# A change to a kernel

A Trainium2 kernel in Tile. Each change is traced through the code before it is run; then its result is given, and at the end why.

## The inputs

From the reference program:

~~~python
D_MODEL = 1024
BATCH = 1
SEQ = 1024
DEPTH = 1
ML_H = 4
ML_HD = D_MODEL // 8
ML_W = ML_H * ML_HD
ML_CONV = 4
ML_CHUNK = 64
ATT_H = 8
ATT_KV = 2
ATT_HD = 64
ATT_W = ATT_H * ATT_HD
WINDOW = 128
ATT_BLOCK = WINDOW
ROPE_THETA = 10000.0
MIX_W = ML_W + ATT_W
IN_COLS = 4 * ML_W + 2 * ML_H + ATT_W + 2 * ATT_KV * ATT_HD
D_FF = 2816
FFN_CONV = 3
N_MOD = 6
RMS_EPS = 1e-6
kernel_name = "hybrid_mlstm_swa_convffn_layer"
_drawn_inputs = setup_inputs
def setup_inputs(seed: int = 0) -> dict:
    key = jax.random.key(seed)
    ks = jax.random.split(key, 24)
    f32 = jnp.float32
    nrm = lambda k, shp, s: jax.random.normal(k, shp, f32) * s
    gain = lambda k, shp: 1.0 + 0.05 * jax.random.normal(k, shp, f32)
    L = DEPTH
    f_bias = jnp.linspace(3.0, 6.0, ML_H, dtype=f32)[None, :] + nrm(ks[7], (L, ML_H), 0.1)
    return {
        "x": nrm(ks[0], (BATCH, SEQ, D_MODEL), 1.0),
        "c": nrm(ks[1], (BATCH, D_MODEL), 1.0),
        "w_ada": nrm(ks[2], (L, D_MODEL, N_MOD * D_MODEL), 0.5 * D_MODEL ** -0.5),
        "b_ada": nrm(ks[3], (L, N_MOD * D_MODEL), 0.02),
        "pre_mix_g": gain(ks[4], (L, D_MODEL)),
        "w_in": nrm(ks[5], (L, D_MODEL, IN_COLS), D_MODEL ** -0.5),
        "ml_conv_w": nrm(ks[6], (L, ML_CONV, 2 * ML_W), ML_CONV ** -0.5),
        "ml_conv_b": nrm(ks[8], (L, 2 * ML_W), 0.02),
        "ml_i_b": nrm(ks[9], (L, ML_H), 0.1),
        "ml_f_b": f_bias,
        "ml_norm_g": gain(ks[10], (L, ML_H, ML_HD)),
        "attn_sinks": nrm(ks[11], (L, ATT_H), 1.0),
        "attn_norm_g": gain(ks[12], (L, ATT_W)),
        "w_out": nrm(ks[13], (L, MIX_W, D_MODEL), MIX_W ** -0.5),
        "post_mix_g": gain(ks[14], (L, D_MODEL)),
        "pre_ffn_g": gain(ks[15], (L, D_MODEL)),
        "w_up": nrm(ks[16], (L, D_MODEL, 2 * D_FF), D_MODEL ** -0.5),
        "ffn_conv_w": nrm(ks[17], (L, FFN_CONV, 2 * D_FF), FFN_CONV ** -0.5),
        "ffn_conv_b": nrm(ks[18], (L, 2 * D_FF), 0.02),
        "w_down": nrm(ks[19], (L, D_FF, D_MODEL), D_FF ** -0.5),
        "post_ffn_g": gain(ks[20], (L, D_MODEL)),
    }
def setup_inputs(seed=0):
    import zlib
    import numpy as np
    out = dict(_drawn_inputs(seed))
    spreads = {}
    factors = {'pre_mix_g': 3.941,
     'ml_conv_b': 64.0,
     'ml_i_b': 200.0,
     'ml_norm_g': 7.908,
     'attn_sinks': 22.9,
     'attn_norm_g': 4.366,
     'post_mix_g': 4.058,
     'pre_ffn_g': 2.942,
     'ffn_conv_b': 7.449,
     'post_ffn_g': 4.208}
    for name, (base, spread) in spreads.items():
        noise = np.random.default_rng([zlib.crc32(name.encode()), seed]).standard_normal(out[name].shape)
        drawn = base * np.exp(spread * noise) if base else spread * noise
        out[name] = __import__('jax').numpy.asarray(drawn.astype(out[name].dtype))
    for name, factor in factors.items():
        out[name] = (out[name] * factor).astype(out[name].dtype)
    return out
~~~

## The kernel

This version passes the check below. Parts that the changes do not touch are left out, as marked.

~~~python
import math
from contextlib import ExitStack
import numpy as np
import concourse.bass as bass
import concourse.tile as tile
from concourse import mybir
from concourse._compat import with_exitstack
F32 = mybir.dt.float32
F32R = mybir.dt.float32r
AF = mybir.ActivationFunctionType
ALU = mybir.AluOpType
AX = mybir.AxisListType
PSUM = bass.MemoryType.PSUM
DRAM = bass.MemoryType.DRAM
P = 128
D = 1024
S = 1024
NB = S // P
KD = D // P
ML_H = 4
HD = 128
ATT_H = 8
DFF = 2816
NFF = DFF // P
EPS = 1e-6
NEG = -1e30
C_BADA = 0
C_PREMIX = C_BADA + 48
C_PREFFN = C_PREMIX + 8
C_POSTMIX = C_PREFFN + 8
C_POSTFFN = C_POSTMIX + 8
C_MIXG = C_POSTFFN + 8
C_MLCW = C_MIXG + 8
C_MLCB = C_MLCW + 32
C_FCW = C_MLCB + 8
C_FCB = C_FCW + 3 * 2 * NFF
NCOL = C_FCB + 2 * NFF
K_ID = 0
K_COS = K_ID + 128
K_SIN = K_COS + 256
NCONST = K_SIN + 256
VG = 264
VW = HD + 2
ATT0 = ML_H * VW
MIXC = ATT0 + 512
# ... lines 46 to 62 left out
):
    nc = tc.nc
    V, A, G, T = nc.vector, nc.scalar, nc.gpsimd, nc.tensor
    def f(ap):
        return ap.bitcast(F32)
    def bc(ap, axis, shape):
        return ap.unsqueeze(axis).to_broadcast(shape)
    def split(hi, lo, src, eng=V):
        A.copy(hi, src)
        eng.tensor_tensor(lo, src, f(hi), op=ALU.subtract)
    def mm3(ps, lh, ll, rh, rl, first, last):
        T.matmul(ps, lh, rh, start=first, stop=False)
        T.matmul(ps, lh, rl, start=False, stop=False)
        T.matmul(ps, ll, rh, start=False, stop=last)
    def rstd_of(dst, ssq, n):
        G.tensor_scalar(dst, ssq, 1.0 / n, EPS, op0=ALU.mult, op1=ALU.add)
        G.tensor_tensor(dst, dst, neghalf[:, : dst.shape[1]], op=ALU.pow)
    cp = ctx.enter_context(tc.tile_pool(name="const", bufs=1))
    drp = ctx.enter_context(tc.tile_pool(name="scratch", bufs=1, space=DRAM))
    ident = cp.tile([P, P], F32, name="ident")
    cv = cp.tile([P, NCOL], F32, name="cv")
    rw = cp.tile([P, 16], F32, name="rw")
    ones = cp.tile([P, P], F32, name="ones")
    neghalf = cp.tile([P, 8], F32, name="neghalf")
    mod = cp.tile([P, 48], F32, name="mod")
    gains = cp.tile([P, 4, 8], F32, name="gains")
    nsink = cp.tile([P, 8], F32, name="nsink")
    g_mix, g_ffn, p_mix, p_ffn = (gains[:, i, :] for i in range(4))
    g_dram = drp.tile([2, D], F32, name="g_dram")
    u_dram = drp.tile([32, P], F32, name="u_dram")
    x1_dram = drp.tile([S, D], F32, name="x1_dram")
    hp = ctx.enter_context(tc.tile_pool(name="hT", bufs=1))
    mixp = ctx.enter_context(tc.tile_pool(name="mix", bufs=1))
    wp = ctx.enter_context(tc.tile_pool(name="w", bufs=1))
    px = ctx.enter_context(tc.tile_pool(name="psum_x", bufs=1, space=PSUM))
    adap = tc.alloc_tile_pool(name="ada", bufs=1, side="right")
    py = tc.alloc_tile_pool(name="psum_y", bufs=1, space=PSUM)
    mm = lambda name: px.tile([P, 512], F32, tag="mm", bufs=2, name=name)
    pB = lambda name: px.tile([P, 512], F32, tag="B", bufs=2, name=name)
    pA = lambda name: py.tile([P, 512], F32, tag="A", bufs=2, name=name)
    pC = lambda name: py.tile([P, 512], F32, tag="C", bufs=2, name=name)
    def block_tile(b, name):
        return mixp.tile([P, MIXC], F32, tag=f"mix{b}", name=name)
    def transposed_pair(i, name):
        return tuple(hp.tile([P, KD, 512], F32R, tag=f"{part}{i}", name=f"{name}{part}{i}") for part in ("hi", "lo"))
    def w_raw(name):
        return wp.tile([P, 4 * VG], F32, tag="raw", bufs=3, name=name)
    def w_pair(name):
        return tuple(wp.tile([P, 4 * VG], F32R, tag=part, bufs=3, name=f"{name}{part}") for part in ("hi", "lo"))
    def w_unit(src, w, name, engs=(V,), dst=None):
        raw = w_raw(f"{name}raw")
        nc.sync.dma_start(raw[:, :w], src)
        hi, lo = (dst or w_pair)(name)
        n = w // len(engs)
        for i, eng in enumerate(engs):
            s = slice(i * n, (i + 1) * n)
            split(hi[:, s], lo[:, s], raw[:, s], eng)
        return hi, lo
    cb = adap.tile([P, D], F32, name="cb")
    kp = tc.alloc_tile_pool(name="keys", bufs=1, side="right")
    khi = kp.tile([P, 2, S], F32R, name="khi")
    klo = kp.tile([P, 2, S], F32R, name="klo")
    G.memset(f(khi), 0.0)
    G.memset(f(klo), 0.0)
    ap0 = tc.alloc_tile_pool(name="start", bufs=1, side="right")
    xT = ap0.tile([P, KD, S], F32, name="xT")
    crow, cth = (ap0.tile([P, D], F32, tag=f"w{i}", name=n)[0:1, :] for i, n in enumerate(("crow", "cth")))
    nc.scalar.dma_start(crow, c)
    half = cp.tile([1, P], F32, name="half")
# ... lines 132 to 134 left out
    A.activation(cth, crow, AF.Tanh, scale=0.5)
    V.scalar_tensor_tensor(crow, cth, 1.0, crow, op0=ALU.add, op1=ALU.mult)
    for h in range(2):
        ps = mm(f"cb{h}")
        T.matmul(ps, half, crow[:, 512 * h : 512 * (h + 1)], start=True, stop=True)
        A.copy(cb[:, 512 * h : 512 * (h + 1)], ps)
    def ada_chunk(j, w, pool):
        nc.sync.dma_start(w, w_ada[j * P : (j + 1) * P, :])
        if pool:
            G.tensor_tensor(w, w, cb, op=ALU.mult)
            A.activation(w, w, AF.Copy, accum_out=mod[:, j : j + 1])
        else:
            V.scalar_tensor_tensor(w, w, 1.0, cb, op0=ALU.mult, op1=ALU.mult, accum_out=mod[:, j : j + 1])
    def mod_shift(part, k0, k1):
        s = slice(8 * part + k0, 8 * part + k1)
        V.tensor_tensor(mod[:, s], mod[:, s], cv[:, C_BADA + 8 * part + k0 : C_BADA + 8 * part + k1], op=ALU.add)
    def mod_gain(dst, part, base, k0, k1, plus):
        mod_shift(part, k0, k1)
        V.scalar_tensor_tensor(
            dst[:, k0:k1], mod[:, 8 * part + k0 : 8 * part + k1], plus,
            cv[:, base + k0 : base + k1], op0=ALU.add, op1=ALU.mult,
        )
    units = []
    NU = 22
    def ensure(n):
        while len(units) < min(n, NU):
            u = len(units)
            if u in (2, 3):
                units.append(w_unit(w_vg[u - 2], 4 * VG, f"w{u}"))
            else:
                units.append(w_unit(w_in[u if u < 2 else u - 2], 1024, f"w{u}", (G if u >= 10 else V,)))
    hT = [transposed_pair(i, "hT") for i in range(2)]
    ssq = cp.tile([P, NB], F32, name="ssq")
    rst = cp.tile([P, NB], F32, name="rst")
# ... lines 169 to 188 left out
    gb = cp.tile([P, KD], F32, name="gb")
    V.scalar_tensor_tensor(gb, cv[:, C_BADA + 8 : C_BADA + 16], 1.0, cv[:, C_PREMIX : C_PREMIX + 8], op0=ALU.add, op1=ALU.mult)
    def ada_tile(i, j):
        i = i if i < 10 else (i - 10) ^ 1
        if i < 2:
            return ap0.tile([P, D], F32, tag=f"w{i}", name=f"ada{j}")
        return block_tile(i - 2, f"ada{j}")[:, :D]
# ... lines 196 to 211 left out
    def ada_bg(n):
        for _ in range(n):
            j = ada_left.pop(0)
            ada_chunk(j, lp.tile([P, D], F32, tag="w", bufs=3, name=f"ada{j}"), False)
    def token_group(u, n, evac):
        (h0, l0), (h1, l1) = units[u], units[u + 1]
        uh = [h0[:, : 4 * n].rearrange("p (k n) -> p k n", k=4), h1[:, : 4 * n].rearrange("p (k n) -> p k n", k=4)]
        ul = [l0[:, : 4 * n].rearrange("p (k n) -> p k n", k=4), l1[:, : 4 * n].rearrange("p (k n) -> p k n", k=4)]
        for b in range(NB):
            hi, lo = hT[b // 4]
            ts = slice((b % 4) * P, (b % 4 + 1) * P)
            ps = mm(f"tg{u}_{b}")
            for k in range(KD):
                mm3(ps[:, :n], hi[:, k, ts], lo[:, k, ts], uh[k // 4][:, k % 4, :], ul[k // 4][:, k % 4, :], k == 0, k == KD - 1)
            evac(b, ps)
# ... lines 227 to 236 left out
    mix = [block_tile(b, f"mix{b}") for b in range(NB)]
    vscale = 0.25 / math.sqrt(HD)
    def mix_v(b):
        return mix[b][:, :ATT0].rearrange("p (h v) -> p h v", h=ML_H)
    def mix_chunk(b, k):
        return mix_v(b)[:, k, :HD] if k < ML_H else mix[b][:, ATT0 + (k - ML_H) * P : ATT0 + (k - ML_H + 1) * P]
    ap_ = tc.alloc_tile_pool(name="att", bufs=1, side="right")
    vat = ap_.tile([P, NB, P], F32, name="vat")
    trig = ap_.tile([P, 2, NB, 32], F32, name="trig")
    nc.scalar.dma_start(trig.rearrange("p t b f -> p (t b f)"), consts[:, K_COS:])
    cos, sin = trig[:, 0], trig[:, 1]
    gates = cp.tile([P, 64], F32, name="gates")
    def rope(dst, src, b, nh):
        cb_ = cos[:, b, :].unsqueeze(1).unsqueeze(1).to_broadcast([P, nh, 2, 32])
        sb_ = sin[:, b, :].unsqueeze(1).to_broadcast([P, nh, 32])
        ta = ap_.tile([P, 256], F32, tag="ra", bufs=2, name=f"ra{b}_{nh}")
        tb = ap_.tile([P, 256], F32, tag="rb", bufs=2, name=f"rb{b}_{nh}")
        ta = ta[:, : nh * 64].rearrange("p (h t f) -> p h t f", h=nh, t=2)
        tb = tb[:, : nh * 64].rearrange("p (h t f) -> p h t f", h=nh, t=2)
        V.tensor_tensor(ta, src, cb_, op=ALU.mult)
        V.tensor_tensor(tb[:, :, 0, :], src[:, :, 1, :], sb_, op=ALU.mult)
        V.tensor_tensor(tb[:, :, 1, :], src[:, :, 0, :], sb_, op=ALU.mult)
        G.tensor_tensor(dst[:, :, 0, :], ta[:, :, 0, :], tb[:, :, 0, :], op=ALU.subtract)
        G.tensor_tensor(dst[:, :, 1, :], ta[:, :, 1, :], tb[:, :, 1, :], op=ALU.add)
    def kv_evac(b, ps):
        kr = ap_.tile([P, 256], F32, tag="qr", bufs=2, name=f"kr{b}")
        rope(kr[:, :P].rearrange("p (h t f) -> p h t f", h=2, t=2),
             ps[:, :P].rearrange("p (h t f) -> p h t f", h=2, t=2), b, 2)
        A.copy(vat[:, b, :], ps[:, P : 2 * P])
        pk = pB(f"pk{b}")
        T.transpose(pk[:, :P], kr[:, :P], ident)
        ts = slice(b * P, (b + 1) * P)
        for g in range(2):
            r = slice(64 * g, 64 * g + 64)
            A.copy(khi[r, g, ts], pk[r, :P])
            V.tensor_tensor(klo[r, g, ts], pk[r, :P], f(khi[r, g, ts]), op=ALU.subtract)
    masks = ap_.tile([P, 2, P], F32, name="masks")
# ... lines 274 to 276 left out
    rsta = cp.tile([P, NB], F32, name="rsta")
    def att_front(gi, b, ps):
        qr = ap_.tile([P, 256], F32, tag="qr", bufs=2, name=f"qr{gi}_{b}")
# ... lines 280 to 284 left out
        qhi = ap_.tile([P, 256], F32R, tag="qhi", bufs=2, name=f"qhi{gi}_{b}")
        qlo = ap_.tile([P, 256], F32R, tag="qlo", bufs=2, name=f"qlo{gi}_{b}")
        A.activation(qhi, pq[:, :256], AF.Copy, scale=0.125)
        V.scalar_tensor_tensor(qlo, pq[:, :256], 0.125, f(qhi), op0=ALU.mult, op1=ALU.subtract)
        den = ap_.tile([P, 4], F32, tag="den", bufs=3, name=f"den{gi}_{b}")
        ngm = ap_.tile([P, 4], F32, tag="ngm", bufs=3, name=f"ngm{gi}_{b}")
        mx = ap_.tile([P, 4], F32, tag="mx", bufs=3, name=f"mx{gi}_{b}")
        es = ap_.tile([P, 4], F32, tag="es", bufs=3, name=f"es{gi}_{b}")
        sinks = rw[:, 8:16].rearrange("p (v j) -> p j v", v=2)[:, 2 * gi : 2 * gi + 2, :]
        nsk = nsink.rearrange("p (v j) -> p j v", v=2)[:, 2 * gi : 2 * gi + 2, :]
        sm = ap_.tile([P, 4, P], F32, tag="sm", bufs=3, name=f"sm{gi}_{b}")
        kn = P if b == 0 else 2 * P
        ks = slice((b + 1) * P - kn, (b + 1) * P)
        for i in range(2):
# ... lines 299 to 304 left out
            else:
                raw = ap_.tile([P, 2, 2 * P], F32, tag="sr", bufs=3, name=f"sr{gi}_{b}_{i}")
# ... lines 307 to 311 left out
        V.tensor_reduce(mx, sm, axis=AX.X, op=ALU.max)
# ... lines 313 to 317 left out
        V.tensor_tensor(den, den, es, op=ALU.add)
        V.reciprocal(den, den)
        return sm, den
    def att_back(gi, b, sm, den):
# ... lines 322 to 325 left out
        for m in range(2) if b else (1,):
            pT = ap_.tile([P, 4, P], F32, tag="pT", bufs=4, name=f"pT{gi}_{b}_{m}")
# ... lines 328 to 344 left out
        if gi == 1:
            sq = ap_.tile([P, 4, P], F32, tag="sm", bufs=3, name=f"asq{b}")
# ... lines 347 to 352 left out
    def v_group(u, p):
        def ev(b, ps):
            A.activation(mix_v(b)[:, 2 * p : 2 * p + 2, :HD], ps[:, :256].rearrange("p (h v) -> p h v", h=2), AF.Copy, scale=vscale)
            if p == 0:
                V.tensor_tensor(gates.rearrange("p (g b) -> p g b", g=8)[:, :, b], ps[:, 256:264], rw[:, 0:8], op=ALU.add)
            else:
                ada_bg(2)
        token_group(u, VG if p == 0 else 256, ev)
# ... lines 361 to 364 left out
    def att_group(u, gi):
        pending = []
        def ev(b, ps):
            pending.append((gi, b, *att_front(gi, b, ps)))
            if len(pending) > 1:
                att_back(*pending.pop(0))
        token_group(u, 256, ev)
        att_back(*pending.pop(0))
# ... lines 373 to 377 left out
    tA = gp.tile([P, 32], F32, name="lgA")
    tB = gp.tile([P, 32], F32, name="lgB")
    tC = gp.tile([P, 32], F32, name="lgC")
    V.scalar_tensor_tensor(tA, gf_, -1.0, gf_, op0=ALU.mult, op1=ALU.min)
    A.activation(tA, tA, AF.Exp)
    V.tensor_scalar(tB, tA, 2.0, None, op0=ALU.add)
    V.reciprocal(tB, tB)
    V.tensor_tensor(tA, tA, tB, op=ALU.mult)
    V.tensor_tensor(tB, tA, tA, op=ALU.mult)
# ... lines 387 to 389 left out
    V.scalar_tensor_tensor(tC, tC, 1.0, tA, op0=ALU.add, op1=ALU.mult)
    V.tensor_scalar(tA, gf_, 0.0, None, op0=ALU.min)
# ... lines 392 to 395 left out
    R = 32
    irow = gp.tile([R, P], F32, name="irow")
    brow = gp.tile([R, P], F32, name="brow")
    arow = gp.tile([R, P], F32, name="arow")
    crow = gp.tile([R, P], F32, name="crow")
    urow = gp.tile([R, P], F32, name="urow")
# ... lines 402 to 404 left out
    V.tensor_tensor(arow, irow, brow, op=ALU.subtract)
    V.tensor_tensor_scan(crow, arow, arow, NEG, op0=ALU.max, op1=ALU.max)
    t1 = gp.tile([R, R], F32, name="gt1")
    t2 = gp.tile([R, R], F32, name="gt2")
    t3 = gp.tile([R, R], F32, name="gt3")
    mrow = gp.tile([R, R], F32, name="mrow")
    mcol = gp.tile([R, R], F32, name="mcol")
# ... lines 412 to 426 left out
    V.tensor_tensor(brow, urow, brow, op=ALU.subtract)
# ... lines 428 to 430 left out
    A.activation(wrow, arow, AF.Exp, bias=urow[:, P - 1 : P])
# ... lines 432 to 435 left out
    gcol = cp.tile([P, 5, 32], F32, name="gcol")
# ... lines 437 to 446 left out
    lp = tc.alloc_tile_pool(name="ml", bufs=1, side="right")
    ensure(10)
    v_group(8, 1)
    def conv_chunk(u, ch, name):
        hi, lo = units[u]
        hi = hi[:, :1024].rearrange("p (k n) -> p k n", k=8)
        lo = lo[:, :1024].rearrange("p (k n) -> p k n", k=8)
        ub = (wp if name[0] == "q" else lp).tile([P, 4 + S], F32, tag="ub", bufs=1, name=f"ub{name}")
# ... lines 455 to 460 left out
        y = lp.tile([P, S], F32, tag="cy", bufs=1, name=f"cy{name}")
        z = lp.tile([P, S], F32, tag=f"z{name[0]}", bufs=2, name=f"z{name}")
# ... lines 463 to 466 left out
        A.activation(z, y, AF.Tanh, scale=0.5)
        V.scalar_tensor_tensor(z, z, 1.0, y, op0=ALU.add, op1=ALU.mult)
        return z
    def ml_head(h, q, k):
        ub = lp.tile([P, NB, P], F32, tag="U", bufs=1, name=f"U{h}")
# ... lines 472 to 475 left out
        sums = lp.tile([P, 8], F32, tag="sums", bufs=2, name=f"sums{h}")
        den = lp.tile([P, 8], F32, tag="mden", bufs=2, name=f"mden{h}")
        tmp = lp.tile([P, 8], F32, tag="mtmp", bufs=2, name=f"mtmp{h}")
        Cst = None
        for g in range(2):
            cs = slice(8 * h + 4 * g, 8 * h + 4 * g + 4)
            us = ub[:, 4 * g : 4 * g + 4, :]
            dm = lp.tile([P, 4, P], F32, tag="dm", bufs=2, name=f"dm{h}_{g}")
# ... lines 484 to 486 left out
            qw = lp.tile([P, 4, P], F32, tag="qw", bufs=2, name=f"qw{h}_{g}")
# ... lines 488 to 496 left out
            sq = lp.tile([P, 4, P], F32, tag="sq", bufs=2, name=f"sq{h}_{g}")
            V.tensor_tensor(sq, pS.rearrange("p (a b) -> p a b", a=4), dm, op=ALU.mult)
            kw = lp.tile([P, 4, P], F32, tag="kw", bufs=2, name=f"kw{h}_{g}")
            V.tensor_tensor(kw, pK.rearrange("p (a b) -> p a b", a=4), bc(ws_c[:, cs], 2, [P, 4, P]), op=ALU.mult)
            for i in range(4):
# ... lines 502 to 507 left out
                if b < NB - 1:
                    st = pB(f"st{h}_{b}")
                    T.matmul(st[:, : HD + 1], kw[:, i, :], v, start=True, stop=True)
                    Cn = lp.tile([P, 130], F32, tag="C", bufs=3, name=f"C{h}_{b}")
# ... lines 512 to 518 left out
                jk = lp.tile([P, P], F32, tag="jk", bufs=1, name=f"jk{h}_{b}")
# ... lines 520 to 531 left out
    def o_group(u, p):
        def ev(b, ps):
            g3 = ps[:, :256].rearrange("p (h v) -> p h v", h=2)
            A.activation(g3, g3, AF.Tanh, scale=0.5)
            ms = mix_v(b)[:, 2 * p : 2 * p + 2, :HD]
            V.scalar_tensor_tensor(ms, g3, 1.0, ms, op0=ALU.add, op1=ALU.mult)
        token_group(u, 256, ev)
# ... lines 539 to 552 left out
    op = tc.alloc_tile_pool(name="wout", bufs=1, side="right")
# ... lines 554 to 559 left out
    prow = op.tile([8, 2, P], F32, name="prow")
# ... lines 561 to 565 left out
    def row_broadcast(i, name):
        t = wp.tile([P, 4 + S], F32, tag="ub", name=name)[:, :D]
        nc.sync.dma_start(t, g_dram[i : i + 1, :].to_broadcast([P, D]))
        return t
# ... lines 570 to 574 left out
    for k in range(KD):
        raw = w_raw(f"woraw{k}")
        nc.sync.dma_start(raw[:, :D], w_out[k * P : (k + 1) * P, :])
        wo.append([op.tile([P, D], F32R, name=f"wo{part}{k}") for part in ("hi", "lo")])
        split(*wo[k], raw[:, :D], G if k % 2 == 0 else V)
    o_group(u + 2, 1)
    h2T = [transposed_pair(i, "h2T") for i in range(2)]
    py = tc.alloc_tile_pool(name="psum_z", bufs=1, space=PSUM)
    ssb = cp.tile([P, 2, NB], F32, name="ssb")
    rsb = cp.tile([P, 2, NB], F32, name="rsb")
    def mix_t(b):
        mhi, mlo = (t[:, :D].rearrange("p (a b) -> p a b", a=KD) for t in w_pair(f"mt{b}"))
        for h in range(2):
            ps = pB(f"mtp{b}_{h}")
            for i in range(4):
                k = 4 * h + i
                T.transpose(ps[:, i * P : (i + 1) * P], mix_chunk(b, k), ident)
            for i in range(4):
                k = 4 * h + i
                gc = cv[:, C_MIXG + k : C_MIXG + k + 1]
                A.activation(mhi[:, k, :], ps[:, i * P : (i + 1) * P], AF.Copy, scale=gc)
                V.scalar_tensor_tensor(mlo[:, k, :], ps[:, i * P : (i + 1) * P], gc, f(mhi[:, k, :]), op0=ALU.mult, op1=ALU.subtract)
        return mhi, mlo
    rounds = [(2 * r, 2 * r + 1) for r in range(NFF // 2 - 2)] + [tuple(range(NFF - 4, NFF))]
    order = []
    for r, js in enumerate(rounds):
        order += [("u", j) for j in js]
        if r > 0:
            at = len(order) - (len(js) - 2)
            order.insert(at, ("d", r - 1))
    order.append(("d", len(rounds) - 1))
    flat = []
    for kind, j in order:
        flat += [2 * j, 2 * j + 1] if kind == "u" else [("d", i) for i in rounds[j]]
    got = {}
    def extra(name):
        return tuple(fp.tile([P, D], F32R, tag=f"x{part}", bufs=2, name=f"{name}{part}") for part in ("hi", "lo"))
    def fensure(n):
        while len(got) < min(n, len(flat)):
            u = flat[len(got)]
            if isinstance(u, tuple):
                got[u] = w_unit(w_down[u[1] * P : (u[1] + 1) * P, :], D, f"fd{u[1]}", dst=extra if u[1] >= NFF - 2 else None)
            else:
                got[u] = w_unit(w_up[u], D, f"fu{u}")
    def funit(u):
        fensure(flat.index(u) + 2)
        return got[u]
    mts = [mix_t(0)]
    for b in range(NB):
# ... lines 624 to 626 left out
        if b == NB - 2:
            fensure(1)
        xb = w_raw(f"xr{b}")[:, :D]
        nc.sync.dma_start(xb, x[b * P : (b + 1) * P, :])
        y = py.tile([P, D], F32, tag="u", bufs=2, name=f"y{b}")
        for h in range(2):
            for k in range(KD):
                cs = slice(512 * h, 512 * (h + 1))
                mm3(y[:, cs], mhi[:, k, :], mlo[:, k, :], wo[k][0][:, cs], wo[k][1][:, cs], k == 0, k == KD - 1)
        t = block_tile(b, f"t{b}")[:, :D]
        A.activation(t, y, AF.Square, accum_out=ssb[:, 0, b : b + 1])
# ... lines 638 to 640 left out
        V.tensor_tensor(xb, xb, t, op=ALU.add)
        nc.scalar.dma_start(x1_dram[b * P : (b + 1) * P, :], xb)
        t = block_tile(b, f"tq{b}")[:, :D]
        A.activation(t, xb, AF.Square, accum_out=ssb[:, 1, b : b + 1])
        rstd_of(rsb[:, 1, b : b + 1], ssb[:, 1, b : b + 1], D)
        t = block_tile(b, f"tn{b}")[:, :D]
        A.activation(t, xb, AF.Copy, scale=rsb[:, 1, b : b + 1])
        hi, lo = h2T[b // 4]
        ts = slice((b % 4) * P, (b % 4 + 1) * P)
        for h in range(2):
# ... lines 651 to 654 left out
            for i in range(4):
                k = 4 * h + i
                e, src = th[:, i * P : (i + 1) * P], ps[:, i * P : (i + 1) * P]
# ... lines 658 to 661 left out
            split(hi[:, 4 * h : 4 * h + 4, ts], lo[:, 4 * h : 4 * h + 4, ts], th.rearrange("p (a b) -> p a b", a=4))
    op.release()
    fp = tc.alloc_tile_pool(name="ffn", bufs=1, side="right")
    acc = [block_tile(b, f"acc{b}")[:, :D] for b in range(NB)]
    aT = {}
    def conv3(pss, ch, t):
        w = lambda i: cv[:, C_FCW + 3 * ch + i : C_FCW + 3 * ch + i + 1]
        n = S // len(pss)
        for i, ps in enumerate(pss):
            A.activation(t[:, n * i : n * (i + 1)], ps, AF.Identity, bias=cv[:, C_FCB + ch : C_FCB + ch + 1], scale=w(2))
        for tap in (1, 0):
            sh = 2 - tap
            for i, ps in enumerate(pss):
                end = min(n * (i + 1) + sh, S)
                to = t[:, n * i + sh : end]
                V.scalar_tensor_tensor(to, ps[:, : end - n * i - sh], w(tap), to, op0=ALU.mult, op1=ALU.add)
    def up(j):
        tt = []
        for v in range(2):
            hi, lo = (t[:, :D].rearrange("p (k n) -> p k n", k=KD) for t in funit(2 * j + v))
            if (j, v) == (1, 0):
                pss = [pB(f"u{j}_{v}_{t}") for t in range(2)]
                banks = pss
            else:
                pss = [py.tile([P, S], F32, tag="u", bufs=2, name=f"u{j}_{v}")]
                banks = [pss[0][:, :512], pss[0][:, 512:]]
            for t in range(2):
                for k in range(KD):
                    mm3(banks[t], hi[:, k, :], lo[:, k, :], h2T[t][0][:, k, :], h2T[t][1][:, k, :], k == 0, k == KD - 1)
            tv = fp.tile([P, S], F32, tag=f"t{v}", bufs=2, name=f"t{j}_{v}")
            conv3(pss, v * NFF + j, tv)
            tt.append(tv)
        A.activation(tt[0], tt[0], AF.Gelu_apprx_tanh)
        V.tensor_tensor(tt[0], tt[0], tt[1], op=ALU.mult)
        ahi = fp.tile([P, S], F32R, tag="ahi", bufs=4, name=f"ahi{j}")
        alo = fp.tile([P, S], F32R, tag="alo", bufs=4, name=f"alo{j}")
        split(ahi, alo, tt[0])
        aT[j] = (ahi, alo)
    g2b = row_broadcast(1, "g2b")
    halves = [slice(512 * h, 512 * (h + 1)) for h in range(2)]
    def down(r):
        dw = [funit(("d", j)) for j in rounds[r]]
        last = r == len(rounds) - 1
        if last:
            x1s = []
            for b in range(NB):
                tag = ("t0", "t1")[b // 2 % 2]
                x1s.append(fp.tile([P, D], F32, tag=tag, bufs=2, name=f"x1_{b}"))
                nc.sync.dma_start(x1s[b], x1_dram[b * P : (b + 1) * P, :])
            junk, yg = (hp.tile([P, KD, 512], F32, tag=tag, name=tag) for tag in ("hi0", "lo0"))
        for b in range(NB):
            ts = slice(b * P, (b + 1) * P)
            for h, cs in enumerate(halves):
                ps = (mm if h == 0 else pB)(f"d{r}_{b}_{h}")
                for k, j in enumerate(rounds[r]):
                    ah, al = aT[j]
                    mm3(ps, ah[:, ts], al[:, ts], dw[k][0][:, cs], dw[k][1][:, cs], k == 0, k == len(dw) - 1)
                if r == 0:
                    A.copy(acc[b][:, cs], ps)
                else:
                    V.tensor_tensor(acc[b][:, cs], acc[b][:, cs], ps, op=ALU.add)
                if last:
                    A.activation(junk[:, 2 * (b % 4) + h, :], acc[b][:, cs], AF.Square, accum_out=ssb[:, h, b : b + 1])
                    V.tensor_tensor(yg[:, 2 * (b % 4) + h, :], acc[b][:, cs], g2b[:, cs], op=ALU.mult)
            if last:
                s2, rs = ssb[:, :, b], rsb[:, 0, b : b + 1]
                G.tensor_scalar(rs, s2[:, 0:1], 1.0 / D, EPS, op0=ALU.mult, op1=ALU.add)
                G.tensor_scalar(rs, s2[:, 1:2], 1.0 / D, rs, op0=ALU.mult, op1=ALU.add)
                G.tensor_tensor(rs, rs, neghalf[:, 0:1], op=ALU.pow)
                for h, cs in enumerate(halves):
                    V.scalar_tensor_tensor(acc[b][:, cs], yg[:, 2 * (b % 4) + h, :], rs, x1s[b][:, cs], op0=ALU.mult, op1=ALU.add)
                    (nc.sync if cs.start == 0 else nc.scalar).dma_start(out[ts, cs], acc[b][:, cs])
    for kind, j in order:
        if kind == "d":
            down(j)
        else:
            up(j)
    fp.release()
    py.release()
def _constants():
    k = np.zeros((P, NCONST), np.float32)
    k[:, K_ID : K_ID + P] = np.eye(P, dtype=np.float32)
    half = 32
    inv = (10000.0 ** (-np.arange(half) / half)).astype(np.float32)
    ang = np.arange(S, dtype=np.float32)[:, None] * inv[None, :]
    for base, fn in ((K_COS, np.cos), (K_SIN, np.sin)):
        t = fn(ang.astype(np.float64)).astype(np.float32).reshape(NB, P, half)
        k[:, base : base + NB * half] = t.transpose(1, 0, 2).reshape(P, NB * half)
    return k
def _columns(v):
    return v.reshape(-1, P).T
# ... lines 753 to 768 left out
    w_up = g["w_up"][0].reshape(KD, P, 2, NFF, P).transpose(3, 2, 1, 0, 4).reshape(2 * NFF, P, D)
    cv = np.concatenate(
        [
            _columns(g["b_ada"][0]),
            _columns(g["pre_mix_g"][0]),
            _columns(g["pre_ffn_g"][0]),
            _columns(g["post_mix_g"][0]),
# ... lines 776 to 799 left out
def kernel(**inputs):
# ... lines 801 to 804 left out
    for name, a in _layout(inputs).items():
        a = np.ascontiguousarray(a)
        arrays[f"in_{name}_dram"] = a
        args.append(nc.dram_tensor(f"in_{name}_dram", a.shape, mybir.dt.from_np(a.dtype), kind="ExternalInput").ap())
    args.append(nc.dram_tensor("out_dram", (S, D), F32, kind="ExternalOutput").ap())
# ... lines 810 to 814 left out
~~~

## The check

Each version is built for the chip and then run in the instruction-level simulator with its race detector on. The run must end, and the outputs must be finite and agree with the reference within bounds. A version can fail by a data race, a semaphore race, a deadlock, NaN or inf, wrong values, a read of memory that it has not written, or a refusal by the build. The simulator fills memory that was never written with NaN and refuses most reads of bytes that still belong to an earlier tile. Tile gives a tile its slot at its first write; tiles of one tag take their slots in the order in which the code first writes them, while other ready work may be reordered; a deadlock over slots is found when the kernel is built.

## Change 1, to the kernel above

~~~diff
--- before.py
+++ after.py
@@ -578,10 +578,15 @@
         wo.append([op.tile([P, D], F32R, name=f"wo{part}{k}") for part in ("hi", "lo")])
         split(*wo[k], raw[:, :D], G if k % 2 == 0 else V)
     o_group(u + 2, 1)
-    h2T = [transposed_pair(i, "h2T") for i in range(2)]
     py = tc.alloc_tile_pool(name="psum_z", bufs=1, space=PSUM)
+    pU = lambda name: py.tile([P, D], F32, tag="u", bufs=2, name=name)
+    halves = [slice(512 * h, 512 * (h + 1)) for h in range(2)]
     ssb = cp.tile([P, 2, NB], F32, name="ssb")
     rsb = cp.tile([P, 2, NB], F32, name="rsb")
+    def pair_tile(pool, tag, name):
+        return pool.tile([P, 2, 4, 512], F32R, tag=tag, name=name)
+    A11, A12 = pair_tile(hp, "hi0", "A11"), pair_tile(hp, "lo0", "A12")
+    F = [hp.tile([P, KD, 512], F32, tag=tag, name=f"F{i}") for i, tag in enumerate(("hi1", "lo1"))]
     def mix_t(b):
         mhi, mlo = (t[:, :D].rearrange("p (a b) -> p a b", a=KD) for t in w_pair(f"mt{b}"))
         for h in range(2):
@@ -595,43 +600,69 @@
                 A.activation(mhi[:, k, :], ps[:, i * P : (i + 1) * P], AF.Copy, scale=gc)
                 V.scalar_tensor_tensor(mlo[:, k, :], ps[:, i * P : (i + 1) * P], gc, f(mhi[:, k, :]), op0=ALU.mult, op1=ALU.subtract)
         return mhi, mlo
-    rounds = [(2 * r, 2 * r + 1) for r in range(NFF // 2 - 2)] + [tuple(range(NFF - 4, NFF))]
-    order = []
-    for r, js in enumerate(rounds):
-        order += [("u", j) for j in js]
-        if r > 0:
-            at = len(order) - (len(js) - 2)
-            order.insert(at, ("d", r - 1))
-    order.append(("d", len(rounds) - 1))
-    flat = []
-    for kind, j in order:
-        flat += [2 * j, 2 * j + 1] if kind == "u" else [("d", i) for i in rounds[j]]
-    got = {}
-    def extra(name):
-        return tuple(fp.tile([P, D], F32R, tag=f"x{part}", bufs=2, name=f"{name}{part}") for part in ("hi", "lo"))
+    EARLY = 3
+    flat = [(j, i) for j in range(EARLY) for i in (1, 2)]
+    for j in range(NFF):
+        flat += [(j, i) for i in ((1, 2, 6, 5, 7, 3, 4) if j >= EARLY else (6, 5, 7, 3, 4))]
+    raws, tees, wq = {}, {}, {}
+    wslots = {}
+    def w_slot(n, name):
+        if n < 6:
+            tag = ("hi", "lo")[n % 2]
+        elif n < 6 + 5:
+            tag = "hi"
+        else:
+            i = (n - 11) % 7
+            if i in (1, 3, 5, 6):
+                if "l" not in wslots:
+                    wslots["l"] = hp.tile([P, 4, 2, 512], F32R, tag="lo1", name="wl")
+                return wslots["l"][:, (1, 3, 5, 6).index(i)]
+            tag = "hi"
+        return wp.tile([P, 4 * VG], F32R, tag=tag, bufs=3, name=name)[:, :D].rearrange("p (a b) -> p a b", a=2)
+    def up_raw(j, v):
+        if (j, v) not in raws:
+            raws[j, v] = w_raw(f"fu{j}_{v}")[:, :D]
+            nc.sync.dma_start(raws[j, v], w_up[2 * j + v])
+        return raws[j, v]
+    def up_tees(j):
+        if j not in tees:
+            g, v = up_raw(j, 0), up_raw(j, 1)
+            t12, t34 = (mixp.tile([P, MIXC], F32, tag=f"mix{3 + i}", name=f"T{j}_{i}") for i in range(2))
+            t = [t12[:, :512], t12[:, 512:D], t34[:, :512], t34[:, 512:D]]
+            b11, b21, b12, b22 = g[:, :512], g[:, 512:], v[:, :512], v[:, 512:]
+            V.tensor_tensor(t[0], b12, b11, op=ALU.subtract)
+            V.tensor_tensor(t[1], b22, t[0], op=ALU.subtract)
+            V.tensor_tensor(t[2], b22, b12, op=ALU.subtract)
+            V.tensor_tensor(t[3], b21, t[1], op=ALU.subtract)
+            tees[j] = t
+        return tees[j]
     def fensure(n):
-        while len(got) < min(n, len(flat)):
-            u = flat[len(got)]
-            if isinstance(u, tuple):
-                got[u] = w_unit(w_down[u[1] * P : (u[1] + 1) * P, :], D, f"fd{u[1]}", dst=extra if u[1] >= NFF - 2 else None)
-            else:
-                got[u] = w_unit(w_up[u], D, f"fu{u}")
-    def funit(u):
-        fensure(flat.index(u) + 2)
-        return got[u]
+        for at in range(len(wq), min(n, len(flat))):
+            j, i = flat[at]
+            src = {
+                1: lambda: up_raw(j, 0)[:, :512],
+                2: lambda: up_raw(j, 0)[:, 512:],
+                3: lambda: up_raw(j, 1)[:, 512:],
+                4: lambda: up_tees(j)[3],
+                5: lambda: up_tees(j)[0],
+                6: lambda: up_tees(j)[1],
+                7: lambda: up_tees(j)[2],
+            }[i]()
+            w = w_slot(at, f"w{j}_{i}")
+            split(w[:, 0], w[:, 1], src)
+            wq[j, i] = w
     mts = [mix_t(0)]
     for b in range(NB):
         if b + 1 < NB:
             mts.append(mix_t(b + 1))
         mhi, mlo = mts[b]
         if b == NB - 2:
-            fensure(1)
+            fensure(2)
         xb = w_raw(f"xr{b}")[:, :D]
         nc.sync.dma_start(xb, x[b * P : (b + 1) * P, :])
-        y = py.tile([P, D], F32, tag="u", bufs=2, name=f"y{b}")
-        for h in range(2):
+        y = pU(f"y{b}")
+        for cs in halves:
             for k in range(KD):
-                cs = slice(512 * h, 512 * (h + 1))
                 mm3(y[:, cs], mhi[:, k, :], mlo[:, k, :], wo[k][0][:, cs], wo[k][1][:, cs], k == 0, k == KD - 1)
         t = block_tile(b, f"t{b}")[:, :D]
         A.activation(t, y, AF.Square, accum_out=ssb[:, 0, b : b + 1])
@@ -645,7 +676,6 @@
         rstd_of(rsb[:, 1, b : b + 1], ssb[:, 1, b : b + 1], D)
         t = block_tile(b, f"tn{b}")[:, :D]
         A.activation(t, xb, AF.Copy, scale=rsb[:, 1, b : b + 1])
-        hi, lo = h2T[b // 4]
         ts = slice((b % 4) * P, (b % 4 + 1) * P)
         for h in range(2):
             ps = mm(f"ht{b}_{h}")
@@ -654,89 +684,255 @@
                 T.transpose(ps[:, i * P : (i + 1) * P], th[:, i * P : (i + 1) * P], ident)
             for i in range(4):
                 k = 4 * h + i
-                e, src = th[:, i * P : (i + 1) * P], ps[:, i * P : (i + 1) * P]
+                e, src = F[b // 4][:, k, ts], ps[:, i * P : (i + 1) * P]
                 if h == 0:
                     V.tensor_scalar(e, src, g_ffn[:, k : k + 1], mod[:, 24 + k : 25 + k], op0=ALU.mult, op1=ALU.add)
                 else:
                     A.activation(e, src, AF.Identity, bias=mod[:, 24 + k : 25 + k], scale=g_ffn[:, k : k + 1])
-            split(hi[:, 4 * h : 4 * h + 4, ts], lo[:, 4 * h : 4 * h + 4, ts], th.rearrange("p (a b) -> p a b", a=4))
+            if b < 4:
+                a = (A11, A12)[h]
+                split(a[:, 0, :, ts], a[:, 1, :, ts], F[0][:, 4 * h : 4 * h + 4, ts])
     op.release()
-    fp = tc.alloc_tile_pool(name="ffn", bufs=1, side="right")
-    acc = [block_tile(b, f"acc{b}")[:, :D] for b in range(NB)]
-    aT = {}
-    def conv3(pss, ch, t):
+    sp = tc.alloc_tile_pool(name="sums", bufs=1, side="right")
+    S1, S2, S3, S4 = (pair_tile(sp, f"S{i}", f"S{i}") for i in (1, 2, 3, 4))
+    def half_tiles(tag, name):
+        t = mixp.tile([P, MIXC], F32, tag=tag, name=name)
+        return t[:, :512], t[:, 512:D]
+    for b in range(4):
+        ts = slice(b * P, (b + 1) * P)
+        f11, f12, f21, f22 = F[0][:, :4, ts], F[0][:, 4:, ts], F[1][:, :4, ts], F[1][:, 4:, ts]
+        s1, s2, s3, s4 = (t.rearrange("p (a b) -> p a b", a=4) for i in (1, 2) for t in half_tiles(f"mix{i}", f"s{i}_{b}"))
+        V.tensor_tensor(s1, f21, f22, op=ALU.add)
+        V.tensor_tensor(s2, s1, f11, op=ALU.subtract)
+        V.tensor_tensor(s3, f11, f21, op=ALU.subtract)
+        V.tensor_tensor(s4, f12, s2, op=ALU.subtract)
+        for s, dst in ((s2, S2), (s1, S1), (s3, S3), (s4, S4)):
+            split(dst[:, 0, :, ts], dst[:, 1, :, ts], s)
+    A22 = pair_tile(hp, "hi1", "A22")
+    for k in range(4):
+        split(A22[:, 0, k, :], A22[:, 1, k, :], F[1][:, 4 + k, :])
+    left = {1: A11, 2: A12, 3: S4, 4: A22, 5: S1, 6: S2, 7: S3}
+    def up_product(ps, j, i, first, last):
+        fensure(flat.index((j, i)) + 6)
+        w, a = wq[j, i], left[i]
+        for k in range(4):
+            ks = slice(k * P, (k + 1) * P)
+            st, en = first and k == 0, last and k == 3
+            T.matmul(ps, w[:, 0, ks], a[:, 0, k, :], start=st, stop=False, skip_group_check=True)
+            T.matmul(ps, w[:, 0, ks], a[:, 1, k, :], start=False, stop=False, skip_group_check=True)
+            T.matmul(ps, w[:, 1, ks], a[:, 0, k, :], start=False, stop=en, skip_group_check=True)
+    def conv3(src, ch, t):
         w = lambda i: cv[:, C_FCW + 3 * ch + i : C_FCW + 3 * ch + i + 1]
-        n = S // len(pss)
-        for i, ps in enumerate(pss):
-            A.activation(t[:, n * i : n * (i + 1)], ps, AF.Identity, bias=cv[:, C_FCB + ch : C_FCB + ch + 1], scale=w(2))
+        A.activation(t, src, AF.Identity, bias=cv[:, C_FCB + ch : C_FCB + ch + 1], scale=w(2))
         for tap in (1, 0):
             sh = 2 - tap
-            for i, ps in enumerate(pss):
-                end = min(n * (i + 1) + sh, S)
-                to = t[:, n * i + sh : end]
-                V.scalar_tensor_tensor(to, ps[:, : end - n * i - sh], w(tap), to, op0=ALU.mult, op1=ALU.add)
+            V.scalar_tensor_tensor(t[:, sh:], src[:, : S - sh], w(tap), t[:, sh:], op0=ALU.mult, op1=ALU.add)
+    NP = 11
+    a_dram = drp.tile([7, NP, P, 512], F32, name="a_dram")
+    PLANE = {1: 0, 7: 1, 2: 2, 4: 3, 5: 4, 6: 5, 3: 6}
+    aT = {}
+    def ff_tile(tag, name):
+        pool, kw = (wp, dict(bufs=1)) if tag == "ub" else (wp, dict(bufs=3)) if tag == "lo" else (mixp, {})
+        n = {"ub": 4 + S, "lo": 4 * VG}.get(tag, MIXC)
+        return pool.tile([P, n], F32, tag=tag, name=name, **kw)[:, :D]
+    gate_c = {}
+    def up_early(j):
+        ps = mm(f"e{j}")
+        ug = ff_tile(("mix0", "ub", "lo")[j], f"ug{j}")
+        up_product(ps, j, 1, True, True)
+        A.copy(ug[:, 512:], ps)
+        up_product(ps, j, 2, False, True)
+        A.copy(ug[:, :512], ps)
+        gate_c[j] = ug
     def up(j):
-        tt = []
-        for v in range(2):
-            hi, lo = (t[:, :D].rearrange("p (k n) -> p k n", k=KD) for t in funit(2 * j + v))
-            if (j, v) == (1, 0):
-                pss = [pB(f"u{j}_{v}_{t}") for t in range(2)]
-                banks = pss
+        px_, py_ = mm(f"X{j}"), pU(f"Y{j}")[:, :512]
+        uv = ff_tile("mix1", f"uv{j}")
+        p1, p5 = half_tiles("mix2", f"q{j}")
+        if j < EARLY:
+            ug = gate_c[j]
+            T.matmul(px_, ident, ug[:, 512:], start=True, stop=True, skip_group_check=True)
+        else:
+            ug = ff_tile("mix0", f"ug{j}")
+            pz = pB(f"Z{j}")
+            up_product(px_, j, 1, True, True)
+            A.copy(p1, px_)
+            up_product(pz, j, 2, True, True)
+            V.tensor_tensor(ug[:, :512], p1, pz, op=ALU.add)
+        up_product(px_, j, 6, False, True)
+        u2 = p1
+        A.copy(u2, px_)
+        up_product(py_, j, 5, True, True)
+        A.copy(p5, py_)
+        up_product(px_, j, 7, False, True)
+        V.tensor_tensor(uv[:, 512:], p5, px_, op=ALU.add)
+        up_product(py_, j, 3, False, True)
+        V.tensor_tensor(uv[:, :512], u2, py_, op=ALU.add)
+        up_product(px_, j, 4, False, True)
+        A.copy(ug[:, 512:], px_)
+        yv = ff_tile("mix5", f"yv{j}")
+        yg = ff_tile("mix7" if j % 2 else ("mix6", "ub")[j // 2 % 2], f"yg{j}")
+        conv3(uv, NFF + j, yv)
+        conv3(ug, j, yg)
+        A.activation(yg, yg, AF.Gelu_apprx_tanh)
+        V.tensor_tensor(yg, yg, yv, op=ALU.mult)
+        aT[j] = yg
+        if j % 2:
+            r = j // 2
+            e, o = aT[j - 1], aT[j]
+            a11, a21, a12, a22 = e[:, :512], e[:, 512:], o[:, :512], o[:, 512:]
+            s12, s4 = ff_tile("lo", f"s12_{r}"), ff_tile("lo", f"s4_{r}")[:, :512]
+            V.tensor_tensor(s12[:, :512], a21, a22, op=ALU.add)
+            V.tensor_tensor(a21, a11, a21, op=ALU.subtract)
+            V.tensor_tensor(s12[:, 512:], s12[:, :512], a11, op=ALU.subtract)
+            V.tensor_tensor(s4, a12, s12[:, 512:], op=ALU.subtract)
+            for p, t in ((0, e), (2, o), (4, s12)):
+                nc.sync.dma_start(a_dram[p : p + 2, r].rearrange("a p c -> p a c"), t.rearrange("p (a c) -> p a c", a=2))
+            nc.sync.dma_start(a_dram[6, r], s4)
+    for j in range(EARLY):
+        up_early(j)
+    for j in range(NFF):
+        up(j)
+    sp.release()
+    dp = tc.alloc_tile_pool(name="down", bufs=1, side="right")
+    STREAM = 4
+    rb = {}
+    def resident(r):
+        if r not in rb:
+            if r < 6:
+                if r % 2 == 0:
+                    rb[r] = hp.tile([P, 2, 4, 512], F32, tag=("hi0", "lo0", "hi1")[r // 2], name=f"rb{r}")
+                    rb[r + 1] = rb[r][:, 1]
+                    rb[r] = rb[r][:, 0]
             else:
-                pss = [py.tile([P, S], F32, tag="u", bufs=2, name=f"u{j}_{v}")]
-                banks = [pss[0][:, :512], pss[0][:, 512:]]
-            for t in range(2):
-                for k in range(KD):
-                    mm3(banks[t], hi[:, k, :], lo[:, k, :], h2T[t][0][:, k, :], h2T[t][1][:, k, :], k == 0, k == KD - 1)
-            tv = fp.tile([P, S], F32, tag=f"t{v}", bufs=2, name=f"t{j}_{v}")
-            conv3(pss, v * NFF + j, tv)
-            tt.append(tv)
-        A.activation(tt[0], tt[0], AF.Gelu_apprx_tanh)
-        V.tensor_tensor(tt[0], tt[0], tt[1], op=ALU.mult)
-        ahi = fp.tile([P, S], F32R, tag="ahi", bufs=4, name=f"ahi{j}")
-        alo = fp.tile([P, S], F32R, tag="alo", bufs=4, name=f"alo{j}")
-        split(ahi, alo, tt[0])
-        aT[j] = (ahi, alo)
+                rb[r] = dp.tile([P, 4, 512], F32, name=f"rb{r}")
+        return rb[r]
+    def w_quarter(dst, r, q):
+        c = 2 * r + q // 2
+        nc.sync.dma_start(dst, w_down[c * P : (c + 1) * P, halves[q % 2]])
+    units = [(i, r) for i in (1, 2, 5, 6, 7, 3, 4) for r in range(NP)]
+    uq, araw = {}, {}
+    def d_slot(name):
+        n = len(uq) * 2 + (name[0] == "B")
+        i = n % 10
+        if i >= 6:
+            return wslots["l"][:, i - 6]
+        return wp.tile([P, 4 * VG], F32R, tag=("hi", "lo")[i % 2], bufs=3, name=name)[:, :D].rearrange("p (a b) -> p a b", a=2)
+    def d_source(i, r):
+        if i == 1 and r < STREAM:
+            t = w_raw(f"ra{i}_{r}")[:, :D]
+            nc.sync.dma_start(t[:, :512], a_dram[PLANE[i], r])
+            w_quarter(t[:, 512:], r, 0)
+            return t[:, :512], t[:, 512:]
+        if (i, r) not in araw:
+            t = w_raw(f"ra{i}_{r}")[:, :D].rearrange("p (a c) -> p a c", a=2)
+            n = min(2, NP - r)
+            nc.sync.dma_start(t[:, :n], a_dram[PLANE[i], r : r + n].rearrange("a p c -> p a c"))
+            for m in range(n):
+                araw[i, r + m] = t[:, m]
+        q = resident(r)
+        if i == 1:
+            w_quarter(q[:, 0], r, 0)
+        elif i == 2:
+            if r < STREAM:
+                w_quarter(q[:, 0], r, 0)
+            w_quarter(q[:, 2], r, 2)
+        elif i == 5:
+            w_quarter(q[:, 1], r, 1)
+            V.tensor_tensor(q[:, 0], q[:, 1], q[:, 0], op=ALU.subtract)
+        elif i == 6:
+            w_quarter(q[:, 3], r, 3)
+            V.tensor_tensor(q[:, 0], q[:, 3], q[:, 0], op=ALU.subtract)
+            V.tensor_tensor(q[:, 1], q[:, 3], q[:, 1], op=ALU.subtract)
+        elif i == 3:
+            V.tensor_tensor(q[:, 2], q[:, 2], q[:, 0], op=ALU.subtract)
+        return araw[i, r], q[:, {1: 0, 2: 2, 5: 0, 6: 0, 7: 1, 3: 3, 4: 2}[i]]
+    def densure(n):
+        for at in range(len(uq), min(n, len(units))):
+            i, r = units[at]
+            a, w = d_source(i, r)
+            pair = []
+            for part, src in (("A", a), ("B", w)):
+                t = d_slot(f"{part}{i}_{r}")
+                split(t[:, 0], t[:, 1], src)
+                pair.append(t)
+            uq[i, r] = pair
+    def d_unit(ps, i, r, first, last, tbs):
+        a, w = uq[i, r]
+        for tb in tbs:
+            ts = slice(tb * P, (tb + 1) * P)
+            T.matmul(ps[tb], a[:, 0, ts], w[:, 0], start=first and r == 0, stop=False, skip_group_check=True)
+            T.matmul(ps[tb], a[:, 0, ts], w[:, 1], start=False, stop=False, skip_group_check=True)
+            T.matmul(ps[tb], a[:, 1, ts], w[:, 0], start=False, stop=last and r == NP - 1, skip_group_check=True)
+    def d_product(ps, i, first, n=NP):
+        for r in range(n):
+            densure(units.index((i, r)) + 4)
+            d_unit(ps, i, r, first, True, range(4))
+    def d_banks(name):
+        u = pU(f"{name}u")
+        return [mm(f"{name}0"), pB(f"{name}1"), u[:, :512], u[:, 512:]]
+    densure(2)
+    X = d_banks("dx")
+    d_product(X, 1, True)
+    sn = [t for i in (0, 1) for t in half_tiles(f"mix{i}", f"p1_{i}")]
+    for tb in range(4):
+        A.copy(sn[tb], X[tb])
+    Z = d_banks("dz")
+    d_product(Z, 2, True)
+    y0 = [dp.tile([P, D], F32, name=f"y0_{tb}") for tb in range(4)]
+    c22 = [dp.tile([P, 512], F32, name=f"c22_{tb}") for tb in range(4)]
+    for tb in range(4):
+        V.tensor_tensor(y0[tb][:, :512], sn[tb], Z[tb], op=ALU.add)
+    Y = Z
+    d_product(Y, 5, True)
+    s5 = [t for i in (2, 3) for t in half_tiles(f"mix{i}", f"p5_{i}")]
+    for tb in range(4):
+        A.copy(s5[tb], Y[tb])
+    d_product(X, 6, False)
+    for tb in range(4):
+        A.copy(sn[tb], X[tb])
+    d_product(X, 7, False)
     g2b = row_broadcast(1, "g2b")
-    halves = [slice(512 * h, 512 * (h + 1)) for h in range(2)]
-    def down(r):
-        dw = [funit(("d", j)) for j in rounds[r]]
-        last = r == len(rounds) - 1
-        if last:
-            x1s = []
-            for b in range(NB):
-                tag = ("t0", "t1")[b // 2 % 2]
-                x1s.append(fp.tile([P, D], F32, tag=tag, bufs=2, name=f"x1_{b}"))
-                nc.sync.dma_start(x1s[b], x1_dram[b * P : (b + 1) * P, :])
-            junk, yg = (hp.tile([P, KD, 512], F32, tag=tag, name=tag) for tag in ("hi0", "lo0"))
-        for b in range(NB):
-            ts = slice(b * P, (b + 1) * P)
-            for h, cs in enumerate(halves):
-                ps = (mm if h == 0 else pB)(f"d{r}_{b}_{h}")
-                for k, j in enumerate(rounds[r]):
-                    ah, al = aT[j]
-                    mm3(ps, ah[:, ts], al[:, ts], dw[k][0][:, cs], dw[k][1][:, cs], k == 0, k == len(dw) - 1)
-                if r == 0:
-                    A.copy(acc[b][:, cs], ps)
-                else:
-                    V.tensor_tensor(acc[b][:, cs], acc[b][:, cs], ps, op=ALU.add)
-                if last:
-                    A.activation(junk[:, 2 * (b % 4) + h, :], acc[b][:, cs], AF.Square, accum_out=ssb[:, h, b : b + 1])
-                    V.tensor_tensor(yg[:, 2 * (b % 4) + h, :], acc[b][:, cs], g2b[:, cs], op=ALU.mult)
-            if last:
-                s2, rs = ssb[:, :, b], rsb[:, 0, b : b + 1]
-                G.tensor_scalar(rs, s2[:, 0:1], 1.0 / D, EPS, op0=ALU.mult, op1=ALU.add)
-                G.tensor_scalar(rs, s2[:, 1:2], 1.0 / D, rs, op0=ALU.mult, op1=ALU.add)
-                G.tensor_tensor(rs, rs, neghalf[:, 0:1], op=ALU.pow)
-                for h, cs in enumerate(halves):
-                    V.scalar_tensor_tensor(acc[b][:, cs], yg[:, 2 * (b % 4) + h, :], rs, x1s[b][:, cs], op0=ALU.mult, op1=ALU.add)
-                    (nc.sync if cs.start == 0 else nc.scalar).dma_start(out[ts, cs], acc[b][:, cs])
-    for kind, j in order:
-        if kind == "d":
-            down(j)
-        else:
-            up(j)
-    fp.release()
+    x1s = []
+    for tb in range(4):
+        V.tensor_tensor(c22[tb], s5[tb], X[tb], op=ALU.add)
+        A.activation(s5[tb], c22[tb], AF.Square, accum_out=ssb[:, 1, 4 + tb : 5 + tb])
+        V.tensor_tensor(c22[tb], c22[tb], g2b[:, 512:], op=ALU.mult)
+        x1s.append(ff_tile(f"mix{4 + tb}", f"x1_{tb}"))
+        nc.sync.dma_start(x1s[tb], x1_dram[tb * P : (tb + 1) * P, :])
+    d_product(Y, 3, False)
+    for tb in range(4):
+        V.tensor_tensor(y0[tb][:, 512:], sn[tb], Y[tb], op=ALU.add)
+    TAIL = 4
+    d_product(X, 4, False, NP - TAIL)
+    for r in range(NP - TAIL, NP):
+        densure(units.index((4, r)) + 1)
+    for tb in range(4):
+        junk = ff_tile("mix0", f"junk{tb}")
+        rs = rsb[:, 0, tb : tb + 1]
+        A.activation(junk, y0[tb], AF.Square, accum_out=ssb[:, 0, tb : tb + 1])
+        rstd_of(rs, ssb[:, 0, tb : tb + 1], D)
+        V.tensor_tensor(y0[tb], y0[tb], g2b, op=ALU.mult)
+        V.scalar_tensor_tensor(y0[tb], y0[tb], rs, x1s[tb], op0=ALU.mult, op1=ALU.add)
+        nc.sync.dma_start(out[tb * P : (tb + 1) * P, :], y0[tb])
+    x1s = []
+    for tb in range(4):
+        x1s.append(ff_tile(f"mix{4 + tb}", f"x1_{4 + tb}"))
+        nc.sync.dma_start(x1s[tb], x1_dram[(4 + tb) * P : (5 + tb) * P, :])
+    for tb in range(4):
+        b = 4 + tb
+        for r in range(NP - TAIL, NP):
+            d_unit(X, 4, r, False, True, [tb])
+        yg, junk = half_tiles(f"mix{1 + tb % 2}", f"fin{tb}")
+        s2, rs = ssb[:, :, b], rsb[:, 0, b : b + 1]
+        A.activation(junk, X[tb], AF.Square, accum_out=ssb[:, 0, b : b + 1])
+        V.tensor_tensor(yg, X[tb], g2b[:, :512], op=ALU.mult)
+        G.tensor_scalar(rs, s2[:, 0:1], 1.0 / D, EPS, op0=ALU.mult, op1=ALU.add)
+        G.tensor_scalar(rs, s2[:, 1:2], 1.0 / D, rs, op0=ALU.mult, op1=ALU.add)
+        G.tensor_tensor(rs, rs, neghalf[:, 0:1], op=ALU.pow)
+        for h, src in enumerate((yg, c22[tb])):
+            V.scalar_tensor_tensor(src, src, rs, x1s[tb][:, halves[h]], op0=ALU.mult, op1=ALU.add)
+            (nc.sync, nc.scalar)[h].dma_start(out[b * P : (b + 1) * P, halves[h]], src)
+    dp.release()
     py.release()
 def _constants():
     k = np.zeros((P, NCONST), np.float32)
~~~

### Trace

1. The hunks, in order.
 - Setup: `h2T` goes. `pU`, `halves`, `A11`/`A12` (tags hi0, lo0, 16 KiB each) and `F` (tags hi1, lo1) arrive.
 - Weights: `rounds`/`order`/`got` become `flat` with `EARLY = 3`, `up_raw` (tag raw, dictionary `raws`), `up_tees` (tags mix3, mix4), `w_slot` (tags hi, lo, then `wl` in lo1) and a new `fensure`.
 - Mix loop: `fensure(1)` becomes `fensure(2)`, `y` comes from `pU`, and the transposed rows go to `F`, with splits into A11/A12 for b < 4.
 - Feed-forward: pool `sums` holds S1..S4, A22 takes hi1, and seven products per j replace the direct matmuls. Activation planes go to `a_dram`.
 - Down: pool `down` holds rb6..rb10, `y0`, `c22`. Seven products each use the four banks of a `d_banks` call, followed by the output.

2. Algebra of the up products. The sums are S1 = A21+A22, S2 = S1−A11, S3 = A11−A21, S4 = A12−S2. The weights are T1 = B12−B11, T2 = B22−T1, T3 = B22−B12, and `t[3]` = B21−T2. Then C11 = P1+P2, U2 = P1+P6, C22 = U2+P7+P5, C12 = U2+P5+P3 and C21 = U2+P7+P4. In `up`, `px_` carries P1, P6, P7, P4 and `py_` carries P5, P3. `uv[:, :512]` is u2 + (P5+P3) and `ug[:, 512:]` is the final `px_`. The signs agree.

3. Does accumulation after an evacuation keep its partial sum? `up_product(px_, j, 6, False, True)` issues with `start=False`. The first matmul into that bank had `start=True` and set the bits, and the Trainium skill's PSUM page says a stop flag changes nothing and engine reads leave the bits alone. For j < 3 the seed is `T.matmul(px_, ident, ug[:, 512:], start=True, ...)`, which goes through the PE. That question closes.

4. Space. `op` is released before `sums`, which is 4 × 16 KiB = 64 KiB. The old `ffn` pool had x tags 4 × 4 KiB, t0/t1 4 × 4 KiB, and ahi/alo 8 × 4 KiB, also 64 KiB. `down` has rb6..rb10 at 5 × 8 KiB = 40 KiB, y0 16 KiB and c22 8 KiB: 64 KiB again. The hp tiles stay 16 KiB, and D = 1024 fits in MIXC = 4·130+512 = 1032. No growth.

5. F and A22 slots. hi1 holds F[0] until the S sums and A11/A12 splits have read it. A22 is first written after that, from F[1] in lo1. `wl` takes lo1 at n = 12, within `up(0)`, after A22 has read F[1]. Orders of first writes are consistent.

6. Raw slots, first trips. `w_raw` is unchanged: `tag="raw", bufs=3`. At b = 6, `fensure(2)` walks flat[0] = (0,1) and flat[1] = (0,2); both read `up_raw(0, 0)`, so one tile, fu0_0, is loaded. Then xr6 and xr7 take raw slots and finish with the mix loop: their last readers are the Square, the scaled Copy and the store to x1_dram.

7. Next raw tiles. `up_early(0)` calls `up_product(ps, 0, 1, ...)`, with `fensure(0 + 6)`. Units 2 to 5 are (1,1), (1,2), (2,1), (2,2), which load fu1_0 and fu2_0. Raw first writes so far: fu0_0, xr6, xr7, fu1_0, fu2_0. The two new tiles can occupy the slots of xr6 and xr7, or whichever two are free while fu0_0 keeps one.

8. Then `up_product(ps, 0, 2, ...)` calls `fensure(1 + 6)`. Unit 6 is flat[6] = (0,6), whose source is `up_tees(0)[1]`. That runs `g, v = up_raw(j, 0), up_raw(j, 1)`. (0,0) is in `raws`, so `g` is the old tile fu0_0, not a reload. (0,1) is not, so fu0_1 is a new raw tile, written by `nc.sync.dma_start(raws[j, v], w_up[2 * j + v])`.

9. Is any of the three slots free for fu0_1? Each holder's last reader:
 - fu0_0: `V.tensor_tensor(t[0], b12, b11, ...)` reads `b11 = g[:, :512]`, and `V.tensor_tensor(t[3], b21, t[1], ...)` reads `g[:, 512:]`, both in `up_tees(0)`. The first also reads `b12` in fu0_1; the second needs t[1], which reads `b22` in fu0_1.
 - fu1_0: read again in `up_tees(1)`, reached at flat[11] = (1,6).
 - fu2_0: read again in `up_tees(2)`, at flat[16] = (2,6).

10. Could fu1_0 or fu2_0 be freed by running their tees first? `up_tees(1)` needs fu1_1 and `up_tees(2)` needs fu2_1. Those are later tiles of the same tag raw, written after fu0_1. Even with free order, each of them needs a fourth slot. All three slots hold a gate half awaiting its value half, and every value half awaits a slot. The tile release depends on all accessors, so fu0_0 cannot be given up before the subtraction that needs fu0_1.

11. Does another path avoid the fourth tile? `raws` is never cleared, so no gate half is reloaded later under a new tile. `up_raw` always draws from `w_raw`, and no hunk alters its `bufs=3`. The early path copies its weights into hi/lo slots, yet the tees still read the raw. The cycle is: fu0_1's DMA waits for the release of fu0_0 (or of fu1_0 or fu2_0), and that release waits for a reader of a value half with no slot.

12. Steady state, for comparison, at j = 10: fu10_0 and fu10_1 are live, then fu11_0 fills the third slot. fu11_1 is first written at (11,6), after (10,3), the last reader of fu10_1, has been traced; fu10_0 ended at its tees. Three slots suffice there. Only the prologue, with three gate halves outstanding, exceeds the count.

13. Other shared slots. Tag lo: w(0,2), w(1,2), w(2,2), then ug2, which takes the slot of w(0,2) after `up_early(0)`. ug2 is read in `up(2)`, while s12_0 and s4_0 rotate through the other two. Tag ub: ug1 ends in `up(1)` before yg2 is written in `up(2)`. Both close.

14. Down products. `araw` holds two planes per raw tile, and the tiles are read in first-write order, so three slots suffice. `resident(4)` creates rb4 and rb5 before r = 5; r = 0..3 for i = 1 are streamed and reloaded at i = 2 by `if r < STREAM`. The T updates of q run 5, 6, 3 in order: B12−B11, then B22−T1 and B22−B12, then B21−T2 before 4. Consistent.

15. `_layout` is partly left out, but the printed `w_up` reshape gives row 2j+v as KD × 128 columns, matching the halves used. It does not bear on the finding.

16. Weighing. The new algebra, PSUM accumulation and space hold on the printed lines. The raw tag needs four simultaneous tiles with three slots, on every schedule, and the cycle lies in the slot allocation itself, before anything executes. The forecast is a deadlock over raw slots, found when the kernel is built, at the load of fu0_1.

Verdict before the run: it deadlocks (chance of passing: 4 in 100).

### Result

The version deadlocked.

~~~text
DeadlockException: Deadlock detected!
Tile rb0_8876 (needed by I-8877, InstDMACopy from kernel.py::811) is waiting for a slot of tag 'hi0' of pool 'hT' (bufs=1); all of that tag's slots are held by A11_4629.
Tile rb2_8919 (needed by I-8920, InstDMACopy from kernel.py::811) is waiting for a slot of tag 'lo0' of pool 'hT' (bufs=1); all of that tag's slots are held by A12_4630.
Tile fu0_1_5650 (needed by I-5651, InstDMACopy from kernel.py::625) is waiting for a slot of tag 'raw' of pool 'w' (bufs=3); all of that tag's slots are held by fu0_0_5371, fu1_0_5621, fu2_0_5629.
Tile rb4_8735 (needed by I-8736, InstDMACopy from kernel.py::811) is waiting for a slot of tag 'hi1' of pool 'hT' (bufs=1); all of that tag's slots are held by A22_5609.
Tile X2_5954 (needed by I-5958, InstMatmult from kernel.py::753) is waiting for a slot of tag 'mm' of pool 'psum_x' (bufs=2); all of that tag's slots are held by X0_5742, X1_5844.
If the tiles on a line above must be live at the same time, raise bufs= for their tag or give some of them another tag.
  line 1006, in kernel: with tile.TileContext(nc, schedule_with_timeline_sim=True) as tc:
~~~

## Trying a fix

Steps 8 to 11 found this fault: `fu0_1` waits for a slot of tag 'raw' (bufs=3), held by `fu0_0`, `fu1_0` and `fu2_0`. The other lines are work queued behind it. Forgetting those three at flat[6] lets each be released after its early splits; `up_tees` reloads that gate half beside its value half.

~~~diff
--- before.py
+++ after.py
@@ -640,4 +640,6 @@
         for at in range(len(wq), min(n, len(flat))):
             j, i = flat[at]
+            if at == 2 * EARLY:
+                raws.clear()
             src = {
                 1: lambda: up_raw(j, 0)[:, :512],
~~~

The six early splits no longer share a raw tile with the tees. Afterwards at most `fuj_0`, `fuj_1` and the next gate half are live, and `fuj_0` ends at its subtractions before the next value half needs a slot: three suffice. Space is unchanged; three gate halves are read twice. The hi, lo, lo1 and mix slots follow the order of use. What remains is a race or a rounding excess in the parts this deadlock hid. Chance of passing: 82 in 100.

The patched version passed the check.

The pass confirms that three `raw` slots suffice once `raws.clear()` ends the early tiles at their splits, and that no second fault stopped the check; the patched version was not run on a chip. The patch cures the fault and adds no order between the loads of a pair. It gives up single loading for j = 0, 1, 2: those three gate halves are read from DRAM twice. No other printed place needs the same mend.

## Why change 1 failed

The rule is that a tile takes its slot at its first write, and with every slot of its tag held it waits for a release, which depends on all of the holder's accessors. Before the change, `w_unit` loaded one raw tile whose only readers were its own splits, so the release of such a tile never waited for a later tile of its tag.

On a chip. The build stops while the instructions are being ordered, so no program exists and nothing reaches a chip.

The trace in hindsight. Steps 8 to 11 decided it, and the message's line for tag 'raw' names exactly the four tiles of the cycle in step 11.

Step 14 has one loose count: "`araw` holds two planes per raw tile". With `n = min(2, NP - r)` and NP = 11, the tile that starts at r = 10 holds one plane. Its conclusion that three slots suffice does not depend on this.

Recounted and right: `flat[11]` = (1,6), `flat[16]` = (2,6), `wl` at n = 12, 64 KiB for each of the three pools, and MIXC = 1032.

Step 11 notes that `raws` is never cleared; the patched version changes just that. The result settles the raw count of steps 6 to 11. The pass of the patched version agrees with steps 2 to 5 and 12 to 14, though no run tested any of them alone. Step 15 touched left-out lines and decided nothing.

To carry over. When a change prefetches one half of several paired loads ahead of the steps that consume both halves, count the live tiles of that tag over the prologue as well as the steady state, and check that some holder can be released by work that needs neither the waiting tile nor a later tile of that tag.
